# A change to a kernel

A Trainium2 kernel in Tile. Each change is traced through the code before it is run; then its result is given, and at the end why.

## The inputs

From the reference program:

~~~python
D_MODEL = 1024
BATCH = 1
SEQ = 512
DEPTH = 1
CHUNK = 64
CONV_WIDTH = 31
CONV_DIM = D_MODEL
RWKV_DIM = D_MODEL
RWKV_HEAD = 64
RWKV_HEADS = RWKV_DIM // RWKV_HEAD
DECAY_LORA = 64
AAA_LORA = 64
GATE_LORA = 128
D_FF = 4 * D_MODEL
N_BRANCH = 2
RMS_EPS = 1e-6
LN_EPS = 1e-5
GN_EPS = 64e-5
RWKV_COLS = 3 * RWKV_DIM + DECAY_LORA + AAA_LORA + GATE_LORA
IN_COLS = 2 * CONV_DIM + RWKV_COLS + N_BRANCH * D_MODEL
kernel_name = 'hybrid_conformer_rwkv7_adaln_block'
_first_inputs = setup_inputs
_narrow_inputs = setup_inputs
~~~

The reference program's inputs, by name, type and shape:

~~~text
x: float32 [1, 512, 1024]
c: float32 [1, 1024]
w_ada: float32 [1, 1024, 6144]
b_ada: float32 [1, 6144]
g_norm1: float32 [1, 1024]
w_in: float32 [1, 1024, 7424]
conv_w: float32 [1, 31, 1024]
conv_b: float32 [1, 1024]
conv_ln_g: float32 [1, 1024]
conv_ln_b: float32 [1, 1024]
w_conv_pw: float32 [1, 1024, 1024]
b_conv_pw: float32 [1, 1024]
rwkv_mix: float32 [1, 3328]
rwkv_w0: float32 [1, 1024]
rwkv_w2: float32 [1, 64, 1024]
rwkv_a0: float32 [1, 1024]
rwkv_a2: float32 [1, 64, 1024]
rwkv_g2: float32 [1, 128, 1024]
rwkv_k_k: float32 [1, 1024]
rwkv_k_a: float32 [1, 1024]
rwkv_r_k: float32 [1, 16, 64]
rwkv_gn_g: float32 [1, 1024]
rwkv_gn_b: float32 [1, 1024]
w_rwkv_o: float32 [1, 1024, 1024]
w_out: float32 [1, 1024, 1024]
g_norm2: float32 [1, 1024]
w_ff1: float32 [1, 1024, 4096]
w_ff2: float32 [1, 4096, 1024]
g_final: float32 [1024]
~~~

## The kernel

This version passes the check below. Parts that the changes do not touch are left out, as marked.

~~~python
from contextlib import ExitStack, contextmanager
import concourse.bass as bass
import concourse.tile as tile
from concourse import mybir
from concourse._compat import with_exitstack
F32 = mybir.dt.float32
F32R = mybir.dt.float32r
AF = mybir.ActivationFunctionType
ALU = mybir.AluOpType
AX = mybir.AxisListType
PSUM = bass.MemoryType.PSUM
P = 128
T = 512
D = 1024
KC = 8
C = 64
NCH = 8
TAPS = 31
WINDOWS = ("cccckk|rrgg", "vvcccckk|rrgg", "vvcccckk|rrgg", "vvggggg|ggggg")
STAGE, BELOW, STEPS = 4, 10, 2
OFF = 5
EARLY = 2
PAD = TAPS - 1
KAPPA = 0.6065306597126334
VEC = {}
_n = 0
for _name, _w in (
    ("c", 8), ("b_ada", 48), ("g_norm1", 8), ("conv_b", 8), ("ln_g", 8), ("ln_b", 8), ("b_pw", 8),
    ("mix", 26), ("w0", 8), ("a0", 8), ("k_k", 8), ("k_a", 8), ("r_k", 8), ("gn_g", 8), ("gn_b", 8),
    ("g_norm2", 8), ("g_final", 8), ("conv_w", 8 * TAPS),
):
    VEC[_name] = (_n, _w)
    _n += _w
NVEC = _n
CST = {}
# ... lines 36 to 39 left out
NCST = _n
@with_exitstack
def tile_block(ctx: ExitStack, tc: tile.TileContext, xT, vec, cst, x0, w_ada, w_in, w2a2, g2w,
               w_pw, w_o, w_out, w_ff1, w_ff2, out):
    nc = tc.nc
    sb = ctx.enter_context(tc.tile_pool(name="sb", bufs=1))
    pools = {}
    ps = ctx.enter_context(tc.tile_pool(name="ps", bufs=1, space=PSUM))
    dve, act, pool, pe = nc.vector, nc.scalar, nc.gpsimd, nc.tensor
    cnt = [0]
    def nm(s):
        cnt[0] += 1
        return f"{s}{cnt[0]}"
    @contextmanager
    def forward(section, g=0, shift=True):
        off = FORWARD[section][g]
        if not off:
            yield
            return
        with tc.high_priority(offset=off):
            a = tc.cur_priority
            yield
            n = tc.cur_priority - a
        if shift:
            tc.cur_priority += n
    A2 = {"BK", "Pt", "s4", "X", "tm", "TT", "kk", "w2t"}
    def t2k(shape=(P, T), dt=F32, tag="t2k", bufs=9):
        home = sb if tag == "t2k" else pools["A2" if tag in A2 else "A"]
        return home.tile(list(shape), dt, name=nm(tag), tag=tag, bufs=bufs)
    def b8(dt=F32, shape=(P, 4, T)):
        return sb.tile(list(shape), dt, name=nm("b8"), tag="b8", bufs=4)
    def g8(dt=F32, shape=(P, 4, T)):
        return pools["B"].tile(list(shape), dt, name=nm("g8"), tag="g8", bufs=8)
    def psum(tag, bufs, shape=(P, T), name=None):
        return ps.tile(list(shape), F32, name=nm(name or tag), tag=tag, bufs=bufs)
    def pmisc(shape=(P, T), name="misc"):
        return psum("misc", 2, shape, name)
    vt = sb.tile([P, NVEC], F32, name="vt")
    ct = sb.tile([P, NCST - P], F32, name="ct")
    def V(name, j=0, w=1):
        o = VEC[name][0] + j
        return vt[:, o:o + w]
    def K(name):
        o, w = CST[name]
        return ct[:, o:o + w]
    ident, gmask, blk32 = (K(n) for n in ("ident", "gmask", "blk32"))
    ones = sb.tile([P, P], F32, name="ones")
    pool.memset(ones, 1.0)
    cmask = sb.tile([P, T], F32, name="cmask")
# ... lines 89 to 91 left out
    cols = sb.tile([P, 136], F32, name="cols")
# ... lines 93 to 99 left out
    for i, e in enumerate((1e-6, 1e-5, 64e-5)):
        pool.memset(eps[:, i:i + 1], e)
    def weighted_sum(dst, terms, split=None):
        so_far, n = psum("acc", 1), len(terms)
        def add(i0, i1):
            for i in range(i0, i1):
                row, col = terms[i]
                if i == 0:
                    dve.tensor_scalar(so_far, row, col, None, ALU.mult)
                else:
                    dve.scalar_tensor_tensor(dst if i == n - 1 else so_far, row, col, so_far, ALU.mult, ALU.add)
        add(0, split or n)
        return lambda: add(split, n)
    def weighted_steps(dst, terms, base):
        so_far, n = psum("acc", 1), len(terms)
        for i, (row, col) in enumerate(terms):
            dve.scalar_tensor_tensor(dst if i == n - 1 else so_far, row, col, so_far if i else base, ALU.mult, ALU.add)
            yield 1
    def ada_sum(m, half, pieces, alloc):
        c0 = m * D + half * 512
        acc = sb.tile([P, 512], F32, name=nm("asum"), tag="asum", bufs=2)
        kc, rows = 0, []
        for n in pieces:
            wa = alloc(n)
            nc.sync.dma_start(wa, w_ada[kc * P:(kc + n) * P, c0:c0 + 512].rearrange("(k p) c -> p k c", p=P))
            rows += [(wa[:, i, :], csil[:, kc + i:kc + i + 1]) for i in range(n)]
            kc += n
        weighted_sum(acc, rows)
        return acc
    def ada_col(m, sums):
        pc = pmisc((P, 8))
        for half in range(2):
            for j in range(4):
                o = pc[:, half * 4 + j:half * 4 + j + 1]
                pe.matmul(o, sums[half][:, j * P:(j + 1) * P], ones[:, 0:1], start=True, stop=True)
        dve.tensor_tensor(ada[:, m * 8:m * 8 + 8], pc, V("b_ada", m * 8, 8), ALU.add)
    def rms_sum(src, ssum, kc):
        if kc == 0:
            act.activation(ssum, src, AF.Square)
        else:
            sq = sb.tile([P, T], F32, name=nm("nsq"), tag="nsq", bufs=2)
            act.activation(sq, src, AF.Square)
            dve.tensor_tensor(ssum, ssum, sq, ALU.add)
    def bcast_rows(dst, rows):
        for q in range(4):
            pe.matmul(dst[:, q * P:(q + 1) * P], e4[:, q, :], rows, start=True, stop=True)
    def rms_rows(pq, sq, start, stop):
        for q in range(4):
            pe.matmul(pq[32 * q:32 * q + 32, :], ones[:, 0:32], sq[:, q * P:(q + 1) * P], start=start, stop=stop,
                      tile_position=(0, 32 * q))
    def rms_finish(ssum, ei):
        pq = pmisc((P, P))
        rms_rows(pq, ssum, True, True)
        return rms_tail(pq, ei)
    def rms_tail(pq, ei):
        rt = sb.tile([P, P], F32, name=nm("nrm"), tag="nrm", bufs=1)
        act.activation(rt, pq, AF.Sqrt, scale=1.0 / D, bias=eps[:, ei:ei + 1])
        dve.reciprocal(rt, rt)
        pr = pmisc((P, T), "rmsb")
        bcast_rows(pr, rt)
        return pr
    def pair(al=None):
        t = [(al or b8)(F32R) for _ in range(2)]
        return lambda kc: t[kc // 4][:, kc % 4, :]
    last, last_low, dense_log = [None], [None], []
    def wload(src, r0, c0, own=None):
        raw = sb.tile([P, KC, P], F32, name=nm("raw"), tag="raw", bufs=2)
        nc.sync.dma_start(raw, src[r0:r0 + D, c0:c0 + P].rearrange("(k p) c -> p k c", p=P))
        wH, wL = ((own or sb).tile([P, KC, P], F32R, name=nm(n), tag="e" + n if own else n, bufs=2) for n in ("wH", "wL"))
        act.copy(wH, raw)
        last_low[0] = pool.tensor_tensor(wL, raw, wH, ALU.subtract)
        return wH, wL, raw
    def wmul(w, aH, aL):
        wH, wL, raw = w
        acc, steps = psum("mm", 3), []
        for kc in range(KC):
            steps.append(pe.matmul(acc, wH[:, kc, :], aH(kc), start=kc == 0, stop=False))
            steps.append(pe.matmul(acc, wH[:, kc, :], aL(kc), start=False, stop=False))
            steps.append(pe.matmul(acc, wL[:, kc, :], aH(kc), start=False, stop=kc == KC - 1))
        last[0] = steps[-1]
        dense_log.append(steps)
        return acc
    def dense(src, r0, c0, aH, aL):
        return wmul(wload(src, r0, c0), aH, aL)
    def after_dense():
        return tc.issue_after(last[0].ins)
    @contextmanager
    def amid(n, d=-1):
        with forward("amid", shift=False), tc.issue_after(dense_log[d][n].ins):
            yield
    def shift_mul(raw, col, eng):
        with tc.issue_after(last_low[0].ins):
            eng.tensor_tensor(raw, raw, col.unsqueeze(2).to_broadcast([P, KC, P]), ALU.mult)
        return raw
    def chunk_sum(raw):
        red = t2k((P, P))
        dve.reduce_sum(red, raw.rearrange("p k c -> p c k"), AX.X)
        return red
    def shift_col(dst, raw, col, eng):
        red = chunk_sum(shift_mul(raw, col, eng))
        with after_dense():
            pe.matmul(dst, red, ones[:, 0:1], start=True, stop=True)
    def w_in_block(c0):
        return dense(w_in, 0, c0, hH, hL)
    def shifted(acc, dst, j):
        act.activation(dst, acc, AF.Copy, scale=mix1[:, j:j + 1])
        dve.scalar_tensor_tensor(dst[:, 1:T], acc[:, 0:T - 1], V("mix", j), dst[:, 1:T], ALU.mult, ALU.add)
    stM = ExitStack()
    mid = stM.enter_context(tc.tile_pool(name="mid", bufs=1))
    st0 = ExitStack()
    start = st0.enter_context(tc.tile_pool(name="start", bufs=1))
    order = ExitStack()
    order.enter_context(tc.manual_schedule())
    xt = [start.tile([P, 4, T], F32, name=nm("xb"), tag="xb", bufs=2) for i in range(2)]
# ... lines 214 to 220 left out
    def wa_load(m, half, pieces, homes=()):
        c0, kc, r = m * D + half * 512, 0, []
        for n in pieces:
            wa = homes[kc // 4][:, kc % 4:kc % 4 + n] if homes else start.tile([P, n, 512], F32, name=nm("wa"), tag="wa", bufs=5)
            nc.sync.dma_start(wa, w_ada[kc * P:(kc + n) * P, c0:c0 + 512].rearrange("(k p) c -> p k c", p=P))
            r += [wa[:, i, :] for i in range(n)]
            kc += n
        return r
    def wa_sum(acc, rows, kcs):
        for kc in kcs:
            dve.scalar_tensor_tensor(acc, rows[kc], csil[:, kc:kc + 1], acc, ALU.mult, ALU.add)
    def wa_acc():
        return sb.tile([P, 512], F32, name=nm("asum"), tag="asum", bufs=2)
    def wa_cols(pc, w, col):
        for j in range(4):
            pe.matmul(pc[:, j:j + 1], w[:, j * P:(j + 1) * P], col, start=True, stop=True)
    def warm(n):
        t = psum("ch", 1)
        for i in range(n):
            pe.matmul(t[:, 0:P], ones, cmask[:, 0:P], start=True, stop=True)
    gal = lambda dt: start.tile([P, 4, T], dt, name=nm("g8"), tag="g8", bufs=4)
    gH, gL = pair(gal), pair(gal)
    early = [D, 0, D + P, P]
    ew = [tuple((sb if n < 2 and i < 2 else start).tile([P, KC, P], dt, name=nm("ew"), tag=tag if n < 2 and i < 2 else "e" + tag,
# ... lines 245 to 248 left out
    def early_load(half):
        for (wH, wL, raw), c0 in zip(ew, early):
            nc.sync.dma_start(raw[:, half * 4:half * 4 + 4], w_in[half * 512:half * 512 + 512, c0:c0 + P].rearrange("(k p) c -> p k c", p=P))
    def early_high(i, half):
        k = slice(half * 4, half * 4 + 4)
        act.copy(ew[i][0][:, k], ew[i][2][:, k])
    def early_low(i, half, eng):
        wH, wL, raw = ew[i]
        k = slice(half * 4, half * 4 + 4)
        eng.tensor_tensor(wL[:, k], raw[:, k], wH[:, k], ALU.subtract)
    def early_mul(i, kcs):
        (wH, wL, raw), acc = ew[i], eacc_p[i]
        for kc in kcs:
            pe.matmul(acc, wH[:, kc, :], gH(kc), start=kc == 0, stop=False)
            pe.matmul(acc, wL[:, kc, :], gH(kc), start=False, stop=False)
            last[0] = pe.matmul(acc, wH[:, kc, :], gL(kc), start=False, stop=kc == KC - 1)
    def early_rows(kc):
        for i in range(4):
            early_mul(i, (kc,))
    def scale(half, pcs):
        b, o = slice(8 + half * 4, 12 + half * 4), slice(half * 4, half * 4 + 4)
        for i, pc in enumerate(pcs):
            dve.tensor_tensor(ada[:, b], pc, ada[:, b] if i else V("b_ada", 8 + half * 4, 4), ALU.add)
        dve.scalar_tensor_tensor(G1[:, o], ada[:, b], 1.0, V("g_norm1", half * 4, 4), ALU.add, ALU.mult)
    def scaled_high(kc):
        act.activation(gH(kc), x0f(kc), AF.Copy, scale=G1[:, kc:kc + 1])
    def scaled_low(kc):
        dve.scalar_tensor_tensor(gL(kc), x0f(kc), G1[:, kc:kc + 1], gH(kc), ALU.mult, ALU.subtract)
    def normed(kc):
        pool.tensor_tensor(x0f(kc), x0f(kc), rs, ALU.mult)
    pq = pmisc((P, P))
    for kc in range(KC):
        sq = sb.tile([P, T], F32, name=nm("nsq"), tag="nsq", bufs=2)
# ... lines 282 to 343 left out
    blk = start.tile([P, P], F32, name="blk")
# ... lines 345 to 347 left out
    for i in range(4):
# ... lines 349 to 352 left out
        if i % 2:
            zp[i // 2] = mid.tile([P, PAD + T], F32, name=nm("z"), tag="z", bufs=3)
# ... lines 355 to 368 left out
    def h_row(kc):
        t = t2k()
        if kc % 2:
            act.activation(t, x0f(kc), AF.Identity, scale=G1[:, kc:kc + 1], bias=ada[:, kc:kc + 1])
        else:
            dve.tensor_scalar(t, x0f(kc), G1[:, kc:kc + 1], ada[:, kc:kc + 1], ALU.mult, ALU.add)
        rows.append(t)
    def low_rank_mul(i, kc):
        acc, (wH, wL, raw) = lacc[i], lw[i]
        pe.matmul(acc, wH[:, kc, :], hH(kc), start=kc == 0, stop=False)
        pe.matmul(acc, wL[:, kc, :], hH(kc), start=False, stop=False)
        last[0] = pe.matmul(acc, wH[:, kc, :], hL(kc), start=False, stop=kc == KC - 1)
# ... lines 381 to 395 left out
    blkr = mid.tile([P, P], F32R, name="blkr")
    act.copy(blkr, blk)
    xwa = t2k()
    sgx = mid.tile([P, T], F32, name="sgx")
    shifted(lacc[0], xwa, 24)
    act.activation(xwa[0:64, :], xwa[0:64, :], AF.Tanh)
    XW, XA = (mid.tile([P, T], F32R, name=n) for n in ("XW", "XA"))
# ... lines 403 to 413 left out
    csum = mid.tile([P, T], F32, name="csum")
    dram = ctx.enter_context(tc.tile_pool(name="dram", bufs=1, space=bass.MemoryType.DRAM))
    conv_d = [dram.tile([P, T], F32, name=f"conv{j}", tag=f"conv{j}") for j in range(KC)]
    queue, ready, zs = [], {}, [None] * KC
    anchor = [None]
    def pin(i):
        return tc.keep_in_program_order(i)
    def block(c0, done):
        wH, wL, raw = wload(w_in, 0, c0)
        acc = psum("mm", 3)
        for kc in range(KC):
            for n, (a_, b_) in enumerate(((wH, hH), (wH, hL), (wL, hH))):
                end = kc == KC - 1 and n == 2
                pin(pe.matmul(acc, a_[:, kc, :], b_(kc), start=kc == n == 0, stop=end))
                if end:
                    done(acc)
                yield
    def fill(n):
        while n and queue:
            name, gen = queue[0]
            if next(gen, gen) is gen:
                ready[name] = True
                queue.pop(0)
            else:
                n -= 1
    def need(name):
        while name not in ready:
            fill(1)
    def conv_in(p):
        sz = []
        def gate(acc):
            sz.append(t2k(tag="cv", bufs=2))
            act.activation(sz[0], acc, AF.Sigmoid)
        def times(acc):
            z = mid.tile([P, PAD + T], F32, name=nm("z"), tag="z", bufs=3)
            pool.memset(z[:, 0:PAD], 0.0)
            dve.tensor_tensor(z[:, PAD:], acc, sz[0], ALU.mult)
            set_z(p, z)
        return [((p, "b"), block(D + p * P, gate)), ((p, "z"), block(p * P, times))]
    def set_z(p, z):
        def taps():
            base = t2k(tag="co", bufs=2)
            w = lambda j: V("conv_w", p * TAPS + j)
            act.activation(base, z[:, 0:T], AF.Identity, scale=w(0), bias=V("conv_b", p))
            for j in range(1, OFF):
                t = sb.tile([P, T], F32, name=nm("nsq"), tag="nsq", bufs=2)
                act.activation(t, z[:, j:j + T], AF.Copy, scale=w(j))
                pool.tensor_tensor(base, base, t, ALU.add)
            yield 0
            o = csum if p == 0 else t2k(tag="co", bufs=2)
            yield from weighted_steps(o, [(z[:, j:j + T], w(j)) for j in range(OFF, TAPS)], base)
            nc.sync.dma_start(conv_d[p], o)
            if p:
                pool.tensor_tensor(csum, csum, o, ALU.add)
        taps_left.append(taps())
        next(taps_left[-1])
    taps_left = []
    def tap(n=1):
        for _ in range(n):
            while taps_left:
                if anchor[0] is None:
                    got = next(taps_left[0], 0)
                else:
                    with tc.issue_after(anchor[0]):
                        got = next(taps_left[0], 0)
                if got != 0:
                    break
                taps_left.pop(0)
    NB = 2
    yo_d = [dram.tile([P, T], F32, name=f"yo{j}", tag=f"yo{j}") for j in range(KC)]
    vb_d = [dram.tile([P, T], F32, name=f"vb{j}", tag=f"vb{j}") for j in range(KC)]
    def r3(ap):
        return ap.rearrange("p (c t) -> p c t", t=C)
    def atile(tag, shape, bufs=1):
        return pools["A2" if tag in A2 else "A"].tile(list(shape), F32, name=nm(tag), tag=tag, bufs=bufs)
    class Grp:
        pass
    def group(g):
        G = Grp()
        G.g, G.blocks = g, [g * NB + b for b in range(NB)]
        G.k, G.a, G.sg, G.sq, G.r, G.v, G.vb = ([None] * NB for _ in range(7))
        G.Pt, G.Pi, G.BK, G.kkn, G.kp, G.bonus = ([None] * NB for _ in range(6))
        return G
    def k_block(G, b):
        def done(acc):
            p = G.blocks[b]
            G.k[b] = t2k(tag="kk", bufs=2)
            shifted(acc, G.k[b], 8 + p)
            G.sq[b] = t2k()
            act.activation(G.sq[b], G.k[b], AF.Square, scale=V("k_k", p))
        return ("k", G.blocks[b]), block(R0 + D + G.blocks[b] * P, done)
    def r_block(G, b):
        def done(acc):
            G.r[b] = t2k()
            shifted(acc, G.r[b], G.blocks[b])
        return ("r", G.blocks[b]), block(R0 + G.blocks[b] * P, done)
    def v_block(G, b):
        def done(acc):
            G.v[b] = t2k()
            shifted(acc, G.v[b], 16 + G.blocks[b])
        return ("v", G.blocks[b]), block(R0 + 2 * D + G.blocks[b] * P, done)
    def low_rank(G, b):
        p = G.blocks[b]
        w2t = pools["A2"].tile([P, 2, P], F32, name=nm("w2t"), tag="w2t", bufs=1)
        nc.sync.dma_start(w2t, w2a2[:, :, p * P:(p + 1) * P])
        w2H = pools["A2"].tile([P, 2, P], F32R, name=nm("w2H"), tag="w2H", bufs=1)
        w2L = pools["A2"].tile([P, P], F32R, name=nm("w2L"), tag="w2L", bufs=1)
        act.copy(w2H, w2t)
        for i in range(2):
            o = slice(64 * i, 64 * i + 64)
            dve.tensor_tensor(w2L[o], w2t[o, i], w2H[o, i], ALU.subtract)
        pw, pa = pmisc(name="pw"), pmisc(name="pa")
        for i, (dst, X) in enumerate(((pw, XW), (pa, XA))):
            o = slice(64 * i, 64 * i + 64)
            pin(pe.matmul(dst, w2H[:, i], X, start=True, stop=False))
            pin(pe.matmul(dst, w2L[o], X[o], start=False, stop=True))
        G.sg[b], G.a[b] = t2k(), t2k()
        act.activation(G.sg[b], pw, AF.Sigmoid, bias=V("w0", p))
        act.activation(G.a[b], pa, AF.Sigmoid, bias=V("a0", p))
        dve.tensor_tensor_scan(G.sg[b], cmask, G.sg[b], 0.0, ALU.mult, ALU.add)
    def norms(G):
        pss = pmisc((P, NB, P), "ss")
        for b in range(NB):
            for q in range(4):
                pin(pe.matmul(pss[32 * q:32 * q + 32, b, :], blk32, G.sq[b][:, q * P:(q + 1) * P], start=True, stop=True,
                              tile_position=(0, 32 * q)))
        G.rn = t2k((P, NB, P), tag="rn", bufs=1)
        G.sqrt = act.activation(G.rn, pss, AF.Sqrt)
        dve.tensor_scalar(G.rn, G.rn, 1e-12, None, ALU.max)
        dve.reciprocal(G.rn, G.rn)
        G.PC = atile("PC", (P, NB, NCH), 2)
        for b in range(NB):
            Pt = G.Pt[b] = atile("Pt", (P, NCH, C + 1), 2)
            pool.memset(Pt[:, :, 0:1], 1.0)
            G.Pi[b] = t2k()
            with tc.issue_after(G.sqrt.ins):
                act.activation(Pt[:, :, 1:], r3(G.sg[b]), AF.Exp, scale=-KAPPA)
                act.activation(G.Pi[b], G.sg[b], AF.Exp, scale=KAPPA)
            pool.tensor_copy(G.PC[:, b, :], Pt[:, :, C])
    def decay_k(G, b):
        p, k, a = G.blocks[b], G.k[b], G.a[b]
        prn = pmisc(name="prn")
        for q in range(4):
            pin(pe.matmul(prn[:, q * P:(q + 1) * P], e4[:, q, :], G.rn[:, b, :], start=True, stop=True))
        kkn = G.kkn[b] = t2k()
        dve.scalar_tensor_tensor(kkn, k, V("k_k", p), prn, ALU.mult, ALU.mult)
        BK = G.BK[b] = atile("BK", (P, NCH, 3 * C), 2)
        ka = t2k()
        pool.tensor_tensor(ka, kkn, a, ALU.mult)
        dve.tensor_tensor(BK[:, :, C:2 * C], r3(ka), r3(G.Pi[b]), ALU.mult)
        act.activation(a, a, AF.Identity, scale=V("k_a", p), bias=ka1[:, p:p + 1])
        kp = G.kp[b] = t2k()
        pool.tensor_tensor(kp, k, a, ALU.mult)
        dve.tensor_tensor(BK[:, :, 0:C], r3(kp), r3(G.Pi[b]), ALU.mult)
        act.copy(BK[64:128, :, 2 * C:3 * C], BK[64:128, :, 0:C])
    def mul_ar(G, b):
        p, r = G.blocks[b], G.r[b]
        if b == 0:
            G.AR = atile("AR", (P, NB, NCH, 2 * C))
        dve.scalar_tensor_tensor(G.AR[:, b, :, 0:C], r3(G.kkn[b]), -1.0, G.Pt[b][:, :, 0:C], ALU.mult, ALU.mult)
        dve.tensor_tensor(G.AR[:, b, :, C:2 * C], r3(r), G.Pt[b][:, :, 1:], ALU.mult)
        dve.scalar_tensor_tensor(r, r, V("r_k", p), G.kp[b], ALU.mult, ALU.mult)
        rH, rL = t2k(dt=F32R), t2k(dt=F32R)
        act.copy(rH, r)
        pool.tensor_tensor(rL, r, rH, ALU.subtract)
        G.bonus[b] = rH, rL
    def transposed(G, b, cq):
        if b == cq == 0:
            G.bkT = atile("bkT", (P, NB, NCH, 2, C))
        pt = pmisc((P, 4, 2, C), "bkt")
        for i in range(4):
            pin(pe.transpose(pt[:, i].rearrange("p e t -> p (e t)"), G.BK[b][:, cq * 4 + i, 0:2 * C], ident))
        cs = slice(cq * 4, cq * 4 + 4)
        act.copy(G.bkT[:, b, cs, 0, :], pt[:, :, 0, :])
        act.copy(G.bkT[0:64, b, cs, 1, :], pt[64:128, :, 1, :])
        act.copy(G.bkT[64:128, b, cs, 1, :], pt[0:64, :, 1, :])
    def gram(G, b, e, cq):
        if b == e == cq == 0:
            G.G = atile("G", (P, NB, 2, NCH, P))
        pg = pmisc((P, 4, P), "pG")
        for i in range(4):
            c = cq * 4 + i
            pin(pe.matmul(pg[:, i, :], G.BK[b][64 * e:64 * e + 64, c, C * e:C * e + 2 * C],
                          G.AR[64 * e:64 * e + 64, b, c, :], start=True, stop=True))
        dve.tensor_tensor(G.G[:, b, e, cq * 4:cq * 4 + 4, :], pg,
                          gmask.unsqueeze(1).to_broadcast([P, 4, P]), ALU.mult)
    def values(G, b):
        if b == 0:
            G.UV = atile("UV", (P, NB, NCH, 2, C))
        v, p = G.v[b], G.blocks[b]
        pv = pmisc((P, 4, 2, C), "pv")
        for i in range(4):
            pin(pe.transpose(pv[:, i].rearrange("p e t -> p (e t)"), v[:, i * P:(i + 1) * P], ident))
        for par in range(2):
            for e in range(2):
                act.copy(G.UV[64 * e:64 * e + 64, b, par::2, e, :], pv[64 * par:64 * par + 64, :, e, :])
        rH, rL = G.bonus[b]
        pb = pmisc(name="bonus")
        pin(pe.matmul(pb, blkr, rH, start=True, stop=False))
        pin(pe.matmul(pb, blkr, rL, start=False, stop=True))
        dve.tensor_tensor(v, pb, v, ALU.mult)
        nc.sync.dma_start(vb_d[p], v)
    def products(G):
        for b in range(NB):
            need(("r", G.blocks[b]))
            mul_ar(G, b)
        for b in range(NB):
            for cq in range(2):
                transposed(G, b, cq)
                fill(3)
            for e in range(2):
                for cq in range(2):
                    gram(G, b, e, cq)
                fill(3)
    def group_solve(G):
        U = NB * NCH
        AD = atile("s4", (P, NB, NCH, 32), 2)
        for q in range(4):
            d, e = q % 2, 1 - q // 2
            act.copy(AD[32 * q:32 * q + 32], G.G[32 * q:32 * q + 32, :, e, :, 32 * d:32 * d + 32])
        tap(3)
        AT = atile("s4", (P, 32, 32), 2)
        anchor[0] = dve.transpose(AT, AD.rearrange("p b c t -> p t (b c)").unsqueeze(2).to_broadcast([P, 32, 2, U])).ins
        X = psum("Y", 1, (P, 32, 16))
        act.copy(X, xi)
        tmp = atile("tm", (P, 144))
        for s in range(31):
            n, w = 31 - s, s // 2 + 1
            tv = tmp[:, 0:n * w].rearrange("p (t c) -> p t c", c=w)
            dve.tensor_tensor(tv, AT[:, s + 1:32, s].unsqueeze(2).to_broadcast([P, n, w]),
                              X[:, s, 0:w].unsqueeze(1).to_broadcast([P, n, w]), ALU.mult)
            anchor[0] = dve.tensor_tensor(X[:, s + 1:32, 0:w], tv, X[:, s + 1:32, 0:w], ALU.add).ins
            if s % STEPS == STEPS - 1:
                tap()
        Xf = atile("s4", (P, 32, 16, 2), 2)
        act.copy(Xf[:, :, :, 0], X)
        dve.stream_shuffle(Xf[:, :, :, 1], Xf[:, :, :, 0], [(i + 16) % 32 for i in range(32)])
        Xv = Xf.rearrange("p t c h -> p t (c h)")
        T1 = atile("s4", (P, 32, 32), 2)
        dve.transpose(T1.rearrange("p u c -> p c u"), Xv.rearrange("p t c -> p c t"))
        TT = atile("TT", (P, 32, 32))
        anchor[0] = dve.transpose(TT.rearrange("p u t -> p t u"), Xv).ins
        for q in range(4):
            d, e = q % 2, 1 - q // 2
            act.copy(G.G[32 * q:32 * q + 32, :, e, :, 32 * d:32 * d + 32],
                     TT[32 * q:32 * q + 32, 0:U, :].rearrange("p (b c) t -> p b c t", b=NB))
        G.T1, G.TT = T1, TT
    def group_solve2(G):
        U = NB * NCH
        T1, TT = G.T1, G.TT
        W = atile("s4", (P, U, 32), 2)
        pw = pmisc((P, U, 32), "sW")
        px = pmisc((P, NB, NCH, 32), "sX")
        los = ((0, 1), (64, 0))
        for u in range(U):
            for lo, e in los:
                pin(pe.matmul(pw[lo + 32:lo + 64, u, :], G.G[lo:lo + 32, u // NCH, e, u % NCH, 32:64], T1[lo:lo + 32, u, :],
                          start=True, stop=True, tile_position=(lo, lo + 32)))
        for lo, e in los:
            act.copy(W[lo + 32:lo + 64], pw[lo + 32:lo + 64])
        fill(BELOW)
        for u in range(U):
            for lo, e in los:
                pin(pe.matmul(px[lo:lo + 32, u // NCH, u % NCH, :], W[lo + 32:lo + 64, u, :], TT[lo + 32:lo + 64, u, :],
                          start=True, stop=True, tile_position=(lo + 32, lo)))
        for lo, e in los:
            act.copy(G.G[lo:lo + 32, :, e, :, 32:64], px[lo:lo + 32])
    def group_chain(G, between):
        Y = atile("Yt", (P, NCH // 2, NB, 2, C))
        S = None
        heads = [(b, e) for b in range(NB) for e in range(2)]
        for c in range(NCH):
            pf = psum("ch", 1, (P, NB, C))
            for b, e in heads:
                lo, ot = 64 * e, 64 * (1 - e)
                if S is not None:
                    pin(pe.matmul(pf[ot:ot + 64, b, :], G.AR[lo:lo + 64, b, c, 0:C], S[lo:lo + 64, b, :],
                                  start=True, stop=False))
                pin(pe.matmul(pf[ot:ot + 64, b, :], G.G[lo:lo + 64, b, e, c, 0:C], G.UV[lo:lo + 64, b, c, e, :],
                              start=S is None, stop=True))
            Fs = atile("F", (P, NB, C), 2)
            act.copy(Fs, pf)
            if c in between:
                between[c]()
            fill(STAGE if c else BELOW)
            pu = psum("ch", 1, (P, NB, C))
            for b, e in heads:
                ot = 64 * (1 - e)
                pin(pe.matmul(pu[ot:ot + 64, b, :], G.G[ot:ot + 64, b, e, c, 0:C], Fs[ot:ot + 64, b, :],
                              start=True, stop=True))
            act.copy(G.UV[64:128, :, c, 0, :], pu[64:128])
            dve.tensor_copy(G.UV[0:64, :, c, 1, :], pu[0:64])
            fill(STAGE)
            if c < NCH - 1:
                pn = psum("ch", 1, (P, NB, C))
                for b, e in heads:
                    lo = 64 * e
                    pin(pe.matmul(pn[lo:lo + 64, b, :], G.bkT[:, b, c, e, :], G.UV[:, b, c, e, :], start=True, stop=True))
                Sn = atile("S", (P, NB, C), 2)
                pcb = G.PC[:, :, c].unsqueeze(2).to_broadcast([P, NB, C])
                if S is None:
                    dve.tensor_tensor(Sn, pn, pcb, ALU.mult)
                else:
                    sp = atile("sp", (P, NB, C))
                    dve.tensor_tensor(sp, pn, S, ALU.add)
                    dve.tensor_tensor(Sn, sp, pcb, ALU.mult)
            if c % 2 == 0:
                py = psum("Y", 1, (P, NB, 2, C))
            for b in range(NB):
                o = py[64 * (c % 2):64 * (c % 2) + 64, b]
                if c:
                    pin(pe.matmul(o, G.AR[:, b, c, C:2 * C], Sd[c % 3][:, b], start=True, stop=False))
                for e in range(2):
                    pin(pe.matmul(o[:, e, :], G.G[:, b, e, c, C:2 * C], G.UV[:, b, c, e, :], start=not c, stop=not c or e == 1))
            if c % 2:
                act.copy(Y[:, c // 2], py)
            if c < NCH - 1:
                S = Sn
                for e in range(2):
                    act.copy(Sd[(c + 1) % 3][64 * e:64 * e + 64, :, e, :], S[64 * e:64 * e + 64])
            tap(2)
        return Y
    def group_post(g, G, Y):
        N = NCH * NB
        Yv = Y.rearrange("p c b e i -> p (c b e) i")
        st = atile("st", (P, 4, N))
        dve.reduce_sum(st[:, 0, :], Yv, AX.X)
        dve.tensor_scalar(st[:, 0, :], st[:, 0, :], 1.0 / C, None, ALU.mult)
        dve.tensor_tensor(Yv, Yv, st[:, 0, :].unsqueeze(2).to_broadcast([P, N, C]), ALU.subtract)
        for i in range(0, N, N // 2):
            sq = t2k((P, N // 2, C))
            act.activation(sq, Yv[:, i:i + N // 2], AF.Square)
            dve.reduce_sum(st[:, 1, i:i + N // 2], sq, AX.X)
        act.activation(st[:, 2, :], st[:, 1, :], AF.Sqrt, scale=1.0 / C, bias=eps[:, 2:3])
        dve.reciprocal(st[:, 3, :], st[:, 2, :])
        dve.tensor_tensor(Yv, Yv, st[:, 3, :].unsqueeze(2).to_broadcast([P, N, C]), ALU.mult)
        yield
        for b in range(NB):
            p = g * NB + b
            o = t2k(tag="vb", bufs=2)
            nc.sync.dma_start(o, vb_d[p])
            G.vb[b] = o
            pt = pmisc(name="post")
            for c in range(NCH // 2):
                pin(pe.transpose(pt[:, c * P:(c + 1) * P], Y[:, c, b].rearrange("p e i -> p (e i)"), ident))
            dve.scalar_tensor_tensor(o, pt, V("gn_g", p), o, ALU.mult, ALU.add)
            fill(6)
            g2t = pools["A"].tile([P, P], F32, name=nm("g2t"), tag="g2t", bufs=1)
            nc.sync.dma_start(g2t, g2w[:, p * P:(p + 1) * P])
            pg = pmisc(name="g2")
            pin(pe.matmul(pg, g2t, sgx, start=True, stop=True))
            dve.scalar_tensor_tensor(o, o, V("gn_b", p), pg, ALU.add, ALU.mult)
            if g < 3:
                nc.sync.dma_start(yo_d[p], o)
    stA, stA2 = ExitStack(), ExitStack()
    pools["A"] = stA.enter_context(tc.tile_pool(name="rwkv", bufs=1))
    pools["A2"] = stA2.enter_context(tc.tile_pool(name="rwkv2", bufs=1))
    xi = pools["A2"].tile([P, 32, 16], F32, name="xi")
    nc.sync.dma_start(xi, x0.rearrange("p (t c) -> p t c", c=16))
    GT0 = R0 + 3 * D + 2 * P
    gate_d = [dram.tile([P, T], F32, name=f"gate{j}", tag=f"gate{j}") for j in range(16)]
    def gate_in(j):
        def done(acc):
            t = t2k(tag="cv", bufs=2)
            act.activation(t, acc, AF.Sigmoid)
            nc.sync.dma_start(gate_d[j], t)
        return ("g", j), block(GT0 + j * P, done)
    def gate_out(j):
        t = t2k()
        nc.sync.dma_start(t, gate_d[j])
        return t
    conv_blocks = iter([x for p in range(2, KC) for x in conv_in(p)])
    gates = iter(range(16))
    pending = {}
    def enqueue(items, G, Gn):
        count = {}
        for kind in items:
            b = count[kind] = count.get(kind, -1) + 1
            queue.append({"c": lambda: next(conv_blocks), "g": lambda: gate_in(next(gates)), "k": lambda: k_block(Gn, b),
                          "r": lambda: r_block(Gn, b), "v": lambda: v_block(G, b)}[kind]())
    Sd = [pools["A"].tile([P, NB, 2, C], F32, name=f"Sd{i}") for i in range(3)]
    for t in Sd:
        pool.memset(t, 0.0)
    G = group(0)
    queue += [f(G, b) for f in (k_block, r_block, v_block) for b in range(NB)]
    fill(62)
    pcol = pmisc((P, 4), "pcol")
    for i in range(4):
        pin(pe.matmul(pcol[:, i:i + 1], reds[i], ones[:, 0:1], start=True, stop=True))
        fill(3)
    ecol = cols[:, 112:116]
    act.copy(ecol, pcol)
    for p in range(2):
        act.activation(eacc[2 * p], eacc[2 * p], AF.Sigmoid, bias=ecol[:, 2 * p:2 * p + 1])
        za = eacc[2 * p + 1]
        dve.scalar_tensor_tensor(za, za, ecol[:, 2 * p + 1:2 * p + 2], eacc[2 * p], ALU.add, ALU.mult)
        set_z(p, zp[p])
    low_rank(G, 0)
    fill(6)
    low_rank(G, 1)
    tap(8)
    fill(10)
    norms(G)
    tap(8)
    fill(20)
    decay_k(G, 0)
    fill(6)
    decay_k(G, 1)
    tap(8)
    fill(24)
    products(G)
    need(("v", 1))
    post = None
    for g in range(4):
        solve, chain = WINDOWS[g].split("|")
        Gn = group(g + 1) if g < 3 else None
        enqueue(solve, G, Gn)
        group_solve(G)
        tap(4)
        if g:
            need(("v", G.blocks[1]))
        fill(12)
        for b in range(NB):
            values(G, b)
            tap(4)
            fill(12)
        if post:
            next(post, 0)
            tap(4)
        if g < 3:
            need(("k", Gn.blocks[0]))
            low_rank(Gn, 0)
            tap(4)
            need(("k", Gn.blocks[1]))
        else:
            need(("g", 10))
        enqueue(chain, G, Gn)
        fill(4)
        group_solve2(G)
        if g == 3:
            stA2.close()
        between = {}
        if g < 3:
            between = {0: lambda: low_rank(Gn, 1), 1: lambda: norms(Gn), 4: lambda: decay_k(Gn, 0), 5: lambda: decay_k(Gn, 1)}
        Y = group_chain(G, between)
        post = group_post(g, G, Y)
        if g < 3:
            products(Gn)
            next(post)
            G = Gn
    next(post)
    fill(30)
    next(post, 0)
    while queue:
        fill(1)
    tap(200)
    stC = ExitStack()
    cpool = stC.enter_context(tc.tile_pool(name="convh", bufs=1))
    yal = lambda dt: cpool.tile([P, 4, T], dt, name=nm("c8"), tag="c8", bufs=4)
    yH, yL = pair(yal), pair(yal)
    for j in range(KC):
        if j < 6:
            t = t2k()
            nc.sync.dma_start(t, yo_d[j])
        else:
            t = G.vb[j - 6]
        act.copy(yH(j), t)
        dve.tensor_tensor(yL(j), t, yH(j), ALU.subtract)
    adac = lambda n: cpool.tile([P, n, 512], F32, name=nm("adac"), tag="adac", bufs=2)
    cH, cL = pair(), pair()
    ct8 = []
    for j in range(KC):
        gt = t2k(tag="cv", bufs=2)
        nc.sync.dma_start(gt, gate_d[8 + j])
        acc = dense(w_o, 0, j * P, yH, yL)
        dve.tensor_tensor(gt, acc, gt, ALU.mult)
        nc.sync.dma_start(gate_d[8 + j], gt)
        if j == 1:
            with after_dense():
                pm = pmisc(name="mean")
                pe.matmul(pm, ones, csum, start=True, stop=True)
            mean = csum
            act.activation(mean, pm, AF.Copy, scale=1.0 / D)
            for i in range(KC):
                ct8.append(t2k())
                nc.sync.dma_start(ct8[i], conv_d[i])
        if j == 2:
            pq = pmisc((P, P))
        if j in (2, 3, 4, 5):
            for i in (2 * j - 4, 2 * j - 3):
                t = ct8[i]
                pool.tensor_tensor(t, t, mean, ALU.subtract)
                sq = sb.tile([P, T], F32, name=nm("nsq"), tag="nsq", bufs=2)
                act.activation(sq, t, AF.Square)
                with after_dense():
                    rms_rows(pq, sq, i == 0, i == KC - 1)
        if j == 6:
            plr = sb.tile([P, T], F32, name=nm("nsq"), tag="nsq", bufs=2)
            with after_dense():
                act.copy(plr, rms_tail(pq, 1))
            for i in range(KC):
                t = ct8[i]
                dve.tensor_tensor(t, t, plr, ALU.mult)
                act.activation(t, t, AF.Silu, scale=V("ln_g", i), bias=V("ln_b", i))
                act.copy(cH(i), t)
                dve.tensor_tensor(cL(i), t, cH(i), ALU.subtract)
        if j in (0, 2):
            if j == 0:
                sums = []
            sums.append(ada_sum(2, j // 2, (1,) * 8, adac))
        if j == 4:
            with after_dense():
                ada_col(2, sums)
            sums = [ada_sum(4, 0, (1,) * 8, adac)]
    stC.close()
    stA.close()
    stM.close()
    pools["B"] = ctx.enter_context(tc.tile_pool(name="late", bufs=1))
    adan = lambda n: pools["B"].tile([P, n, 512], F32, name=nm("adaw"), tag="adaw", bufs=2)
    mH, mL = pair(g8), pair(g8)
    x1t = [pools["B"].tile([P, 4, T], F32, name=nm("x1"), tag="x1", bufs=2) for i in range(2)]
    x1 = lambda j: x1t[j // 4][:, j % 4, :]
    for j in range(KC):
        gt, m1 = gate_out(j), gate_out(8 + j)
        acc = dense(w_pw, 0, j * P, cH, cL)
        dve.scalar_tensor_tensor(gt, acc, V("b_pw", j), gt, ALU.add, ALU.mult)
        dve.tensor_tensor(gt, gt, m1, ALU.add)
        act.copy(mH(j), gt)
        dve.tensor_tensor(mL(j), gt, mH(j), ALU.subtract)
        if j == 1:
            sums.append(ada_sum(4, 1, (4, 4), adan))
        if j == 3:
            with after_dense():
                ada_col(4, sums)
            dve.scalar_tensor_tensor(G2, ada[:, 32:40], 1.0, V("g_norm2", 0, 8), ALU.add, ALU.mult)
        if j == 4:
            sums = [ada_sum(3, 0, (4, 4), adan)]
        if j in (3, 6):
            i = j // 6
            nc.sync.dma_start(x1t[i], xT[i * 512:(i + 1) * 512].rearrange("(k p) t -> p k t", p=P))
    ssum = t2k()
    gH, gL = pair(g8), pair(g8)
    for j in range(KC):
        acc = dense(w_out, 0, j * P, mH, mL)
        dve.scalar_tensor_tensor(x1(j), acc, ada[:, 16 + j:17 + j], x1(j), ALU.mult, ALU.add)
        act.activation(gH(j), x1(j), AF.Copy, scale=G2[:, j:j + 1])
        dve.scalar_tensor_tensor(gL(j), x1(j), G2[:, j:j + 1], gH(j), ALU.mult, ALU.subtract)
        rms_sum(x1(j), ssum, j)
        if j == 1:
            sums.append(ada_sum(3, 1, (4, 4), adan))
        if j == 3:
            with after_dense():
                ada_col(3, sums)
            reds = []
            for f in range(EARLY):
                raw = pools["B"].tile([P, KC, P], F32, name=nm("kraw"), tag="kraw", bufs=EARLY)
                nc.sync.dma_start(raw, w_ff1[:, f * P:(f + 1) * P].rearrange("(k p) c -> p k c", p=P))
                reds.append(shift_mul(raw, ada[:, 24:32], pool))
    rH, rL = pair(g8), pair(g8)
    def relu2(f, src, bias=None):
        t = t2k()
        if bias is None:
            act.activation(t, src, AF.Relu)
        else:
            act.activation(t, src, AF.Relu, bias=bias)
        dve.tensor_tensor(t, t, t, ALU.mult)
        act.copy(rH(f), t)
        dve.tensor_tensor(rL(f), t, rH(f), ALU.subtract)
# ... lines 982 to 1028 left out
    for half in range(2):
# ... lines 1030 to 1036 left out
        sq = sb.tile([P, 256], F32, name=nm("nsq"), tag="nsq", bufs=2)
        act.activation(sq, xo, AF.Square)
        pq = pmisc((P, 64))
        for src, at in ((ssum, half * 256), (sq, 0)):
# ... lines 1041 to 1043 left out
        rt = sb.tile([P, 64], F32, name=nm("nrm"), tag="nrm", bufs=1)
        act.activation(rt, pq, AF.Sqrt, scale=1.0 / D, bias=eps[:, 0:1])
# ... lines 1046 to 1057 left out
_INS = ["xT", "vec", "cst", "x0", "w_ada", "w_in", "w2a2", "g2w", "w_pw", "w_o", "w_out", "w_ff1", "w_ff2"]
# ... lines 1059 to 1061 left out
    def put(name, a):
        o, w = CST[name]
        c[:, o:o + w] = a
# ... lines 1065 to 1074 left out
def _layout(inputs):
    import numpy as np
    def col(a):
        return np.asarray(a).reshape(-1, P).T
    I = {k: np.asarray(v) for k, v in inputs.items()}
# ... lines 1080 to 1094 left out
def kernel(**inputs):
# ... lines 1096 to 1101 left out
    for name in _INS:
        a = np.ascontiguousarray(laid[name])
        arrays[f"in_{name}_dram"] = a
        args.append(nc.dram_tensor(f"in_{name}_dram", a.shape, mybir.dt.from_np(a.dtype), kind="ExternalInput").ap())
    args.append(nc.dram_tensor("out_0_dram", (D, T), F32, kind="ExternalOutput").ap())
# ... lines 1107 to 1111 left out
~~~

## The check

Each version is built for the chip and then run in the instruction-level simulator with its race detector on. The run must end, and the outputs must be finite and agree with the reference within bounds. A version can fail by a data race, a semaphore race, a deadlock, NaN or inf, wrong values, a read of memory that it has not written, or a refusal by the build. The simulator fills memory that was never written with NaN and refuses most reads of bytes that still belong to an earlier tile. Tile gives a tile its slot at its first write; tiles of one tag take their slots in the order in which the code first writes them, while other ready work may be reordered; a deadlock over slots is found when the kernel is built. The race detector takes semaphore waits and drains, with what follows from them, as order. Queue order serves between TensorE's matmuls and transposes, except in the row-tile case below; on another engine it does not order a compute instruction's write after an earlier compute instruction's read, whatever the distance. It also counts as data races, when nothing orders them, two engines on one PSUM bank and 32-partition quadrant, reads included; two matmuls from different row tiles of one tiling mode into one bank and quadrant; and two Pool instructions in which different Q7 cores both read or both write the same 16 partitions, the cores being counted from each operand's start partition. A wait on an engine's compute instruction covers its earlier compute instructions. Most reads of SBUF or PSUM bytes last written under another tensor's name are refused, padding included.

## Change 1, to the kernel above

~~~diff
--- before.py
+++ after.py
@@ -16,8 +16,9 @@
 C = 64
 NCH = 8
 TAPS = 31
-WINDOWS = ("cccckk|rrgg", "vvcccckk|rrgg", "vvcccckk|rrgg", "vvggggg|ggggg")
-STAGE, BELOW, STEPS = 4, 10, 2
+WINDOWS = ("cccckk|rrg", "vvcccckk|rrgg", "vvcccckk|rrgg", "vvgggggg|ggggg")
+STAGE, BELOW, STEPS = 4, 10, 4
+URGENT = 600
 OFF = 5
 EARLY = 2
 PAD = TAPS - 1
@@ -452,7 +453,7 @@
         return [((p, "b"), block(D + p * P, gate)), ((p, "z"), block(p * P, times))]
     def set_z(p, z):
         def taps():
-            base = t2k(tag="co", bufs=2)
+            base = csum if p == 0 else t2k(tag="co", bufs=2)
             w = lambda j: V("conv_w", p * TAPS + j)
             act.activation(base, z[:, 0:T], AF.Identity, scale=w(0), bias=V("conv_b", p))
             for j in range(1, OFF):
@@ -460,11 +461,10 @@
                 act.activation(t, z[:, j:j + T], AF.Copy, scale=w(j))
                 pool.tensor_tensor(base, base, t, ALU.add)
             yield 0
-            o = csum if p == 0 else t2k(tag="co", bufs=2)
-            yield from weighted_steps(o, [(z[:, j:j + T], w(j)) for j in range(OFF, TAPS)], base)
-            nc.sync.dma_start(conv_d[p], o)
+            yield from weighted_steps(base, [(z[:, j:j + T], w(j)) for j in range(OFF, TAPS)], base)
+            nc.sync.dma_start(conv_d[p], base)
             if p:
-                pool.tensor_tensor(csum, csum, o, ALU.add)
+                pool.tensor_tensor(csum, csum, base, ALU.add)
         taps_left.append(taps())
         next(taps_left[-1])
     taps_left = []
@@ -539,6 +539,7 @@
                               tile_position=(0, 32 * q)))
         G.rn = t2k((P, NB, P), tag="rn", bufs=1)
         G.sqrt = act.activation(G.rn, pss, AF.Sqrt)
+    def decays(G):
         dve.tensor_scalar(G.rn, G.rn, 1e-12, None, ALU.max)
         dve.reciprocal(G.rn, G.rn)
         G.PC = atile("PC", (P, NB, NCH), 2)
@@ -559,11 +560,12 @@
         dve.scalar_tensor_tensor(kkn, k, V("k_k", p), prn, ALU.mult, ALU.mult)
         BK = G.BK[b] = atile("BK", (P, NCH, 3 * C), 2)
         ka = t2k()
-        pool.tensor_tensor(ka, kkn, a, ALU.mult)
+        eng = pool if G.g else dve
+        eng.tensor_tensor(ka, kkn, a, ALU.mult)
         dve.tensor_tensor(BK[:, :, C:2 * C], r3(ka), r3(G.Pi[b]), ALU.mult)
         act.activation(a, a, AF.Identity, scale=V("k_a", p), bias=ka1[:, p:p + 1])
         kp = G.kp[b] = t2k()
-        pool.tensor_tensor(kp, k, a, ALU.mult)
+        eng.tensor_tensor(kp, k, a, ALU.mult)
         dve.tensor_tensor(BK[:, :, 0:C], r3(kp), r3(G.Pi[b]), ALU.mult)
         act.copy(BK[64:128, :, 2 * C:3 * C], BK[64:128, :, 0:C])
     def mul_ar(G, b):
@@ -572,7 +574,9 @@
             G.AR = atile("AR", (P, NB, NCH, 2 * C))
         dve.scalar_tensor_tensor(G.AR[:, b, :, 0:C], r3(G.kkn[b]), -1.0, G.Pt[b][:, :, 0:C], ALU.mult, ALU.mult)
         dve.tensor_tensor(G.AR[:, b, :, C:2 * C], r3(r), G.Pt[b][:, :, 1:], ALU.mult)
-        dve.scalar_tensor_tensor(r, r, V("r_k", p), G.kp[b], ALU.mult, ALU.mult)
+    def bonus_parts(G, b):
+        r = G.r[b]
+        dve.scalar_tensor_tensor(r, r, V("r_k", G.blocks[b]), G.kp[b], ALU.mult, ALU.mult)
         rH, rL = t2k(dt=F32R), t2k(dt=F32R)
         act.copy(rH, r)
         pool.tensor_tensor(rL, r, rH, ALU.subtract)
@@ -643,7 +647,7 @@
             dve.tensor_tensor(tv, AT[:, s + 1:32, s].unsqueeze(2).to_broadcast([P, n, w]),
                               X[:, s, 0:w].unsqueeze(1).to_broadcast([P, n, w]), ALU.mult)
             anchor[0] = dve.tensor_tensor(X[:, s + 1:32, 0:w], tv, X[:, s + 1:32, 0:w], ALU.add).ins
-            if s % STEPS == STEPS - 1:
+            if s % STEPS:
                 tap()
         Xf = atile("s4", (P, 32, 16, 2), 2)
         act.copy(Xf[:, :, :, 0], X)
@@ -692,7 +696,8 @@
                 pin(pe.matmul(pf[ot:ot + 64, b, :], G.G[lo:lo + 64, b, e, c, 0:C], G.UV[lo:lo + 64, b, c, e, :],
                               start=S is None, stop=True))
             Fs = atile("F", (P, NB, C), 2)
-            act.copy(Fs, pf)
+            with tc.high_priority(offset=URGENT):
+                act.copy(Fs, pf)
             if c in between:
                 between[c]()
             fill(STAGE if c else BELOW)
@@ -701,22 +706,26 @@
                 ot = 64 * (1 - e)
                 pin(pe.matmul(pu[ot:ot + 64, b, :], G.G[ot:ot + 64, b, e, c, 0:C], Fs[ot:ot + 64, b, :],
                               start=True, stop=True))
-            act.copy(G.UV[64:128, :, c, 0, :], pu[64:128])
-            dve.tensor_copy(G.UV[0:64, :, c, 1, :], pu[0:64])
+            with tc.high_priority(offset=URGENT):
+                act.copy(G.UV[64:128, :, c, 0, :], pu[64:128])
+                dve.tensor_copy(G.UV[0:64, :, c, 1, :], pu[0:64])
             fill(STAGE)
+            if c < NCH - 1 and S is not None:
+                sp = atile("sp", (P, NB, C))
+                for b in range(NB):
+                    act.activation(sp[:, b], S[:, b], AF.Copy, scale=G.PC[:, b, c:c + 1])
             if c < NCH - 1:
                 pn = psum("ch", 1, (P, NB, C))
                 for b, e in heads:
                     lo = 64 * e
                     pin(pe.matmul(pn[lo:lo + 64, b, :], G.bkT[:, b, c, e, :], G.UV[:, b, c, e, :], start=True, stop=True))
                 Sn = atile("S", (P, NB, C), 2)
-                pcb = G.PC[:, :, c].unsqueeze(2).to_broadcast([P, NB, C])
-                if S is None:
-                    dve.tensor_tensor(Sn, pn, pcb, ALU.mult)
-                else:
-                    sp = atile("sp", (P, NB, C))
-                    dve.tensor_tensor(sp, pn, S, ALU.add)
-                    dve.tensor_tensor(Sn, sp, pcb, ALU.mult)
+                with tc.high_priority(offset=URGENT):
+                    if S is None:
+                        anchor[0] = dve.tensor_tensor(Sn, pn, G.PC[:, :, c].unsqueeze(2).to_broadcast([P, NB, C]), ALU.mult).ins
+                    else:
+                        for b in range(NB):
+                            anchor[0] = dve.scalar_tensor_tensor(Sn[:, b], pn[:, b], G.PC[:, b, c:c + 1], sp[:, b], ALU.mult, ALU.add).ins
             if c % 2 == 0:
                 py = psum("Y", 1, (P, NB, 2, C))
             for b in range(NB):
@@ -731,7 +740,7 @@
                 S = Sn
                 for e in range(2):
                     act.copy(Sd[(c + 1) % 3][64 * e:64 * e + 64, :, e, :], S[64 * e:64 * e + 64])
-            tap(2)
+            tap(3 if G.g < 3 else 4)
         return Y
     def group_post(g, G, Y):
         N = NCH * NB
@@ -747,6 +756,10 @@
         act.activation(st[:, 2, :], st[:, 1, :], AF.Sqrt, scale=1.0 / C, bias=eps[:, 2:3])
         dve.reciprocal(st[:, 3, :], st[:, 2, :])
         dve.tensor_tensor(Yv, Yv, st[:, 3, :].unsqueeze(2).to_broadcast([P, N, C]), ALU.mult)
+        g2 = []
+        for b in range(NB):
+            g2.append(t2k((P, P)))
+            nc.sync.dma_start(g2[b], g2w[:, (g * NB + b) * P:(g * NB + b + 1) * P])
         yield
         for b in range(NB):
             p = g * NB + b
@@ -758,10 +771,8 @@
                 pin(pe.transpose(pt[:, c * P:(c + 1) * P], Y[:, c, b].rearrange("p e i -> p (e i)"), ident))
             dve.scalar_tensor_tensor(o, pt, V("gn_g", p), o, ALU.mult, ALU.add)
             fill(6)
-            g2t = pools["A"].tile([P, P], F32, name=nm("g2t"), tag="g2t", bufs=1)
-            nc.sync.dma_start(g2t, g2w[:, p * P:(p + 1) * P])
             pg = pmisc(name="g2")
-            pin(pe.matmul(pg, g2t, sgx, start=True, stop=True))
+            pin(pe.matmul(pg, g2[b], sgx, start=True, stop=True))
             dve.scalar_tensor_tensor(o, o, V("gn_b", p), pg, ALU.add, ALU.mult)
             if g < 3:
                 nc.sync.dma_start(yo_d[p], o)
@@ -811,40 +822,37 @@
     low_rank(G, 0)
     fill(6)
     low_rank(G, 1)
-    tap(8)
     fill(10)
     norms(G)
-    tap(8)
-    fill(20)
+    fill(12)
+    decays(G)
+    fill(12)
     decay_k(G, 0)
     fill(6)
     decay_k(G, 1)
-    tap(8)
-    fill(24)
+    fill(26)
     products(G)
-    need(("v", 1))
+    post = None
     post = None
     for g in range(4):
         solve, chain = WINDOWS[g].split("|")
         Gn = group(g + 1) if g < 3 else None
         enqueue(solve, G, Gn)
         group_solve(G)
-        tap(4)
-        if g:
-            need(("v", G.blocks[1]))
+        for b in range(NB):
+            bonus_parts(G, b)
+        need(("v", G.blocks[1]))
         fill(12)
         for b in range(NB):
             values(G, b)
-            tap(4)
             fill(12)
         if post:
             next(post, 0)
-            tap(4)
         if g < 3:
             need(("k", Gn.blocks[0]))
             low_rank(Gn, 0)
-            tap(4)
             need(("k", Gn.blocks[1]))
+            low_rank(Gn, 1)
         else:
             need(("g", 10))
         enqueue(chain, G, Gn)
@@ -854,7 +862,7 @@
             stA2.close()
         between = {}
         if g < 3:
-            between = {0: lambda: low_rank(Gn, 1), 1: lambda: norms(Gn), 4: lambda: decay_k(Gn, 0), 5: lambda: decay_k(Gn, 1)}
+            between = {0: lambda: norms(Gn), 1: lambda: decays(Gn), 3: lambda: decay_k(Gn, 0), 5: lambda: decay_k(Gn, 1)}
         Y = group_chain(G, between)
         post = group_post(g, G, Y)
         if g < 3:
@@ -889,25 +897,24 @@
         dve.tensor_tensor(gt, acc, gt, ALU.mult)
         nc.sync.dma_start(gate_d[8 + j], gt)
         if j == 1:
+            act.activation(csum, csum, AF.Copy, scale=1.0 / D)
             with after_dense():
-                pm = pmisc(name="mean")
-                pe.matmul(pm, ones, csum, start=True, stop=True)
-            mean = csum
-            act.activation(mean, pm, AF.Copy, scale=1.0 / D)
+                mean = psum("Y", 1, name="mean")
+                pe.matmul(mean, ones, csum, start=True, stop=True)
             for i in range(KC):
                 ct8.append(t2k())
                 nc.sync.dma_start(ct8[i], conv_d[i])
         if j == 2:
             pq = pmisc((P, P))
-        if j in (2, 3, 4, 5):
-            for i in (2 * j - 4, 2 * j - 3):
+        if j in (2, 3, 4):
+            for i in range(3 * j - 6, min(3 * j - 3, KC)):
                 t = ct8[i]
-                pool.tensor_tensor(t, t, mean, ALU.subtract)
+                dve.tensor_tensor(t, t, mean, ALU.subtract)
                 sq = sb.tile([P, T], F32, name=nm("nsq"), tag="nsq", bufs=2)
                 act.activation(sq, t, AF.Square)
                 with after_dense():
                     rms_rows(pq, sq, i == 0, i == KC - 1)
-        if j == 6:
+        if j == 5:
             plr = sb.tile([P, T], F32, name=nm("nsq"), tag="nsq", bufs=2)
             with after_dense():
                 act.copy(plr, rms_tail(pq, 1))
@@ -921,7 +928,7 @@
             if j == 0:
                 sums = []
             sums.append(ada_sum(2, j // 2, (1,) * 8, adac))
-        if j == 4:
+        if j == 6:
             with after_dense():
                 ada_col(2, sums)
             sums = [ada_sum(4, 0, (1,) * 8, adac)]
@@ -942,7 +949,7 @@
         dve.tensor_tensor(mL(j), gt, mH(j), ALU.subtract)
         if j == 1:
             sums.append(ada_sum(4, 1, (4, 4), adan))
-        if j == 3:
+        if j == 4:
             with after_dense():
                 ada_col(4, sums)
             dve.scalar_tensor_tensor(G2, ada[:, 32:40], 1.0, V("g_norm2", 0, 8), ALU.add, ALU.mult)
~~~

### Trace

1. Inventory, in diff order.
 - `WINDOWS`, `STEPS`, `URGENT`: block order and tap rate.
 - `set_z`: one tile `base` (csum for p=0, tag "co" bufs 2 otherwise) replaces `base` plus `o`.
 - `norms` splits off `decays`; `decay_k` takes DVE for group 0; `mul_ar` splits off `bonus_parts` (rH, rL, tag t2k).
 - `group_solve`: taps at `s % 4 != 0`.
 - `group_chain`: priorities, `sp` made by ACT before `pn`, `Sn` by a fused DVE op, anchors, 3 or 4 taps.
 - `group_post`: g2w pieces in two t2k tiles, before the yield.
 - Driver: taps removed, fills moved, `low_rank(Gn, 1)` earlier.
 - Conv stage: mean in PSUM tag "Y", rows at j=2..4, tail at j=5, `ada_col(2)` at j=6, `ada_col(4)` at j=4.

2. Windows. "c" count is 4+4+4=12, matching p=2..7 with two blocks each. "g" count is 1+2+2+6+5=16, matching `iter(range(16))`. Before window 3 five gates are issued (0..4), and its solve part brings 5..10, so `need(("g", 10))` terminates. k, r and v keep two each per group. No iterator runs out.

3. `need` spins for ever if its name is not queued. First-phase fills are 62+12+6+10+12+12+6+26=146, with 24 more in `products`, against 6*24=144 steps. v1 is thus done before group 0's solve, and the next generator call after exhaustion marks it. Values reads v after the now unconditional `need(("v", G.blocks[1]))`. norms(group 0) runs at step 90, past the 48 of k0 and k1; `mul_ar` has its own `need` of r.

4. Convolution values. `weighted_steps(base, terms, base)` reads base only at i=0 and writes it only at i=25; partial sums live in PSUM "acc". In-place is therefore exact. For p=0, csum gets taps 0..4 and then the rest, and the DMA to `conv_d[0]` precedes `pool.tensor_tensor(csum, csum, base)` of p=1 in the generator order. csum has full-width writes first, by the Identity activation.

5. Taps and slots: is there a cycle? Each p has 26 yields. New counts: solve 3+23=26, chain 24 (32 in group 3), so 50, 100, 150, 208. Base now holds a "co" slot through all 26 steps.
 Window 0: `need(("k", ...))` drains z2 and z3. Taps so far 26, so all reads of z0 are written and z3 can take its slot. base3 needs base1, whose taps come later, in the chain and the next solve. base3's writer is an ACT op; its dependents are Pool adds, nsq tiles and taps(3). None feeds the chain, solve or pinned matmuls, so ready work passes it.

6. Window 1: at the drain of z5, taps number 76, so p=2 has 24 of 26. z5 needs z2's slot, hence taps 25 and 26, emitted after chain c=0 with an anchor on `Sn`. Meanwhile z5's multiply holds one "mm" bank and one "cv" slot. The chain up to that `Sn` needs pinned blocks k, k and the start of r, with two other mm slots. Slots come from a free pool, so those two can rotate; k and r evacuate to kk and t2k, not z. Gates need cv, of which one slot remains. The wait is finite.
 Window 2: taps 126, p=4 has 22 of 26; z7 waits for tap 130, after c=1. Fills by then are 4+10+14+8=36 beyond the k blocks, again only r blocks. base7 waits for p=5, finished at 156 in group 3's solve; nothing there depends on base7. The "acc" bank is used in p order. No cycle is found.

7. Live t2k tiles, nine slots. Group 0: r0,r1,a0,a1,Pi0,Pi1,kkn0,ka0,kp0 = 9, then six. decay_k(1), with v0: r0,r1,a1,Pi1,kkn0,kp0,v0,kkn1,ka1 = 9; kp1 takes ka1's slot after the BK multiply, which does not need kp1. Steady chain at c=5: r0,r1,kkn0,kp0,a1,Pi1,kkn1,ka1,kp1 = 9. After products: r0,r1,kp0,kp1 plus two sq and two g2 = 8. Next window: bonus_parts peaks at 4+2+2=8, then rH,rL twice, g2 twice, v twice = 8. `next(post, 0)` frees g2 before k's sq. With low_rank(Gn,1) early there are six (sq, sg, a), and norms at c=0 frees sq before r0 completes. All fit.

8. `sp` and `Sn`: old (pn+S)*PC, new pn*PC + S*PC, equal up to rounding. `G.PC[:, b, c:c+1]` is [128,1], legal as an ACT scale and DVE scalar. pn is written on both halves for each b by the four heads, sp only from c=1 to 6, as it is read. Only one tensor input is in PSUM. PC has two buffers for G and Gn. `decays` at c=1 precedes decay_k at c=3 and 5, so rn, Pi and Pt exist in time; low_rank(Gn,1) precedes norms and decays.

9. `bonus_parts` needs r and kp unchanged: AR reads r earlier, Tile orders the in-place write after it. values reads `G.bonus[b]` afterwards. For group 3, stA2 closes later than those reads, and both tiles are in sb anyway. g2[b] is fully loaded [128,128] before its matmul.

10. Mean. csum is scaled by 1/D, then the ones matmul sums 128 partitions: the same mean. Tag "Y" has one bank; X and py are finished. The subtract moves from Pool to DVE, which PSUM needs, since GpSimd has no PSUM access (the Trainium skill's PSUM page). Ranges are 0-2, 3-5, 6-7, start at 0, stop at 7, tail at j=5. ones matmul and ACT scale are ordered by csum.

11. ada sums: ada_col(2) at j=6 precedes the reassignment of `sums`; ada_col(4) at j=4 stands before the existing j=4 statement, so it takes both m=4 halves. asum's two buffers free in order. G2 is first read in the w_out loop.

12. Priorities alter choice among ready work; F, S and ch tiles keep their first-write order. Anchors always name an earlier DVE instruction. The bank rule among engines is served by Tile's tracking.

13. Weighing: no wrong value or unwritten read was found. The riskiest new access is z5's first write with p=2's last taps emitted later; the line that closes it is `acc = psum("mm", 3)`, whose two other slots let the chain reach that anchor. The remaining doubt is the builder's handling of it. Forecast: it passes.

Verdict before the run: it passes the check (chance of passing: 77 in 100).

### Result

The version passed the check. It also gave the right result on a Trainium2 chip.

## Why change 1 passed

A near version deadlocked:

~~~text
DeadlockException: Deadlock detected!
Tile z599_3574 (needed by I-3575, InstMemset from kernel.py::450) is waiting for a slot of tag 'z' of pool 'mid' (bufs=3); all of that tag's slots are held by z223_1347, z400_2399, z416_2484.
Tile co417_2487 (needed by I-2488, InstActivation from kernel.py::458) is waiting for a slot of tag 'co' of pool 'rwkv' (bufs=2); all of that tag's slots are held by co224_1350, co401_2402.
Tile nsq420_2495 (needed by I-2496, InstActivation from kernel.py::461) is waiting for a slot of tag 'nsq' of pool 'sb' (bufs=2); all of that tag's slots are held by nsq418_2489, nsq419_2492.
[cut]
~~~

From that version to this one:

~~~diff
--- before.py
+++ after.py
@@ -18,5 +18,5 @@
 TAPS = 31
 WINDOWS = ("cccckk|rrg", "vvcccckk|rrgg", "vvcccckk|rrgg", "vvgggggg|ggggg")
-STAGE, BELOW, STEPS = 4, 10, 2
+STAGE, BELOW, STEPS = 4, 10, 4
 URGENT = 600
 OFF = 5
@@ -648,5 +648,5 @@
                               X[:, s, 0:w].unsqueeze(1).to_broadcast([P, n, w]), ALU.mult)
             anchor[0] = dve.tensor_tensor(X[:, s + 1:32, 0:w], tv, X[:, s + 1:32, 0:w], ALU.add).ins
-            if s % STEPS == STEPS - 1:
+            if s % STEPS:
                 tap()
         Xf = atile("s4", (P, 32, 16, 2), 2)
@@ -741,5 +741,5 @@
                 for e in range(2):
                     act.copy(Sd[(c + 1) % 3][64 * e:64 * e + 64, :, e, :], S[64 * e:64 * e + 64])
-            tap(2 if G.g < 3 else 4)
+            tap(3 if G.g < 3 else 4)
         return Y
     def group_post(g, G, Y):
~~~

The danger is a `tag="z", bufs=3` tile whose slot is freed by taps written behind pinned matmuls that themselves need an "mm" bank held until that tile is written. Each conv row takes 26 taps. Here `if s % STEPS:` with `STEPS` 4 gives 23 taps, plus `tap(3)` before them, and the chain's `tap(3 if G.g < 3 else 4)` gives 24: 50 per window. When window 2's queue is drained, 126 taps are written. Row 6 needs row 3's z (104), already free; row 7 needs row 4's (130), reached after c=1.

The near version has 15+3+16=34 per window: 86 at that drain, 102 after the chain. Row 3 still lacks two taps, which are written in group 3's solve. By order of creation z223, z400, z416 and z599 are likely rows 3, 4, 5 and 6. Rows 6 and 7 then likely hold two "mm" banks and both "cv" slots; window 2's first gate keeps the third bank, so the second gate's pinned matmuls (step 73 of the chain's queue, in the second fill of c=6) cannot go, nor can the `pn` matmuls of c=6 behind them, whose `Sn` anchors the taps that row 3 still needs. The message is cut, so this closing part is likely, not shown. The deciding rule, slots taken at first write and in written order per tag, comes from the checker's stated rules; the counts come from the code.

The trace in hindsight. The forecast was right. Steps 5 and 6 decided it, with tap totals 50, 100, 150 and 208, which recount correctly. Step 6 has one false phrase: "the start of r". Fills up to c=0 are 4+10+14=28, so the whole first r block and 4 steps of the second. Step 6 never names row 6, where the near version stuck, nor base4, base5 and base6; the waiting `co417` of the message is likely base5. Step 13 credits `acc = psum("mm", 3)`; that line is not in the near diff, and the near version deadlocked with it, so the tap rate is what closes the case. The fill total 146 and the t2k counts hold. The pass settles the doubt about the builder's handling of z5 and z7.

To carry over. When a change alters how often side work is emitted between pinned matmuls, total the emissions up to each point where a block needs a rotating slot. Compare that total with the one at which the slot's former row finishes, and check what pinned work stands between.
